# A change to a kernel

A Trainium2 kernel in Tile. Each change is traced through the code before it is run; then its result is given, and at the end why.

## The inputs

From the reference program:

~~~python
D_MODEL = 1024
BATCH = 1
SEQ = 256
DEPTH = 4
N_MIXERS = 3
PLE_DIM = 256
D_FF = 2816
EPS = 1e-6
HG_HEADS = 8
HG_DK = D_MODEL // HG_HEADS
HG_DV = D_MODEL // HG_HEADS
HG_CHUNK = 64
ML_HEADS = 4
ML_DQK = D_MODEL // 2 // ML_HEADS
ML_DV = D_MODEL // ML_HEADS
ML_CHUNK = 64
ML_GATE_CAP = 15.0
SW_HEADS = 16
SW_KV_HEADS = 4
SW_GROUP = SW_HEADS // SW_KV_HEADS
SW_HD = 64
WINDOW = 128
SW_BLOCK = 128
N_A = (DEPTH + 2) // 3
N_B = (DEPTH + 1) // 3
N_C = DEPTH // 3
kernel_name = "hybrid_hgrn2_mlstm_swa_macaron"
_drawn_inputs = setup_inputs
def setup_inputs(seed: int = 0) -> dict:
    key = jax.random.key(seed)
    ks = jax.random.split(key, 24)
    f32 = jnp.float32
    def nrm(k, shape, fan_in):
        return jax.random.normal(k, shape, f32) * (fan_in ** -0.5)
    D = D_MODEL
    b_if = jnp.concatenate([
        0.1 * jax.random.normal(ks[11], (N_B, ML_HEADS), f32),
        jnp.linspace(3.0, 6.0, ML_HEADS, dtype=f32)[None, :] + 0.1 * jax.random.normal(ks[12], (N_B, ML_HEADS), f32),
    ], axis=-1)
    return {
        "x": jax.random.normal(ks[0], (BATCH, SEQ, D), f32),
        "p": jax.random.normal(ks[1], (DEPTH, BATCH, SEQ, PLE_DIM), f32),
        "norm_gains": 1.0 + 0.02 * jax.random.normal(ks[2], (DEPTH, 4, D), f32),
        "w_ffn_gu": nrm(ks[3], (DEPTH, 2, D, 2 * D_FF), D),
        "w_ffn_down": nrm(ks[4], (DEPTH, 2, D_FF, D), D_FF),
        "w_ple_gate": nrm(ks[5], (DEPTH, D, D), D),
        "w_ple_proj": nrm(ks[6], (DEPTH, PLE_DIM, D), PLE_DIM),
        "hg_lower_bounds": 0.5 * jax.random.normal(ks[7], (DEPTH, D), f32),
        "hg_w_in": nrm(ks[8], (N_A, D, 4 * D), D),
        "hg_g_norm": 1.0 + 0.02 * jax.random.normal(ks[9], (N_A, HG_DV), f32),
        "hg_w_out": nrm(ks[10], (N_A, D, D), D),
        "ml_w_qkvo": nrm(ks[13], (N_B, D, 2 * ML_HEADS * ML_DQK + 2 * D), D),
        "ml_w_if": nrm(ks[14], (N_B, D, 2 * ML_HEADS), D),
        "ml_b_if": b_if,
        "ml_norm": 1.0 + 0.02 * jax.random.normal(ks[15], (N_B, D), f32),
        "ml_w_out": nrm(ks[16], (N_B, D, D), D),
        "sw_w_qkv": nrm(ks[17], (N_C, D, (SW_HEADS + 2 * SW_KV_HEADS) * SW_HD), D),
        "sw_q_norm": 1.0 + 0.02 * jax.random.normal(ks[18], (N_C, SW_HD), f32),
        "sw_k_norm": 1.0 + 0.02 * jax.random.normal(ks[19], (N_C, SW_HD), f32),
        "sw_sinks": 0.5 * jax.random.normal(ks[20], (N_C, SW_HEADS), f32),
        "sw_w_o": nrm(ks[21], (N_C, SW_HEADS * SW_HD, D), SW_HEADS * SW_HD),
    }
def setup_inputs(seed=0):
    import zlib
    import numpy as np
    out = dict(_drawn_inputs(seed))
    spreads = {}
    factors = {'hg_lower_bounds': 2.838,
     'hg_g_norm': 4.099,
     'ml_norm': 7.529,
     'sw_q_norm': 8.0,
     'sw_k_norm': 8.0,
     'sw_sinks': 200.0}
    for name, (base, spread) in spreads.items():
        noise = np.random.default_rng([zlib.crc32(name.encode()), seed]).standard_normal(out[name].shape)
        drawn = base * np.exp(spread * noise) if base else spread * noise
        out[name] = __import__('jax').numpy.asarray(drawn.astype(out[name].dtype))
    for name, factor in factors.items():
        out[name] = (out[name] * factor).astype(out[name].dtype)
    return out
~~~

## The kernel

This version passes the check below. Parts that the changes do not touch are left out, as marked.

~~~python
from collections import deque
from contextlib import ExitStack
import numpy as np
import concourse.bass as bass
import concourse.tile as tile
from concourse import mybir
from concourse.masks import make_identity
F32 = mybir.dt.float32
F32R = mybir.dt.float32r
I32 = mybir.dt.int32
AF = mybir.ActivationFunctionType
ALU = mybir.AluOpType
AX = mybir.AxisListType
PSUM = bass.MemoryType.PSUM
P = 128
D = 1024
T = 256
NT = T // P
KT = D // P
DEPTH = 4
FF = 2816
FT = FF // P
PLE = 256
EPS = 1e-6
U = 1024
# ... lines 26 to 31 left out
SLAB = 1028
# ... lines 33 to 35 left out
ML_H, ML_DV = 4, 256
ML_CAP = 15.0
SW_H, SW_G, SW_D = 16, 4, 64
AHEAD = 3
K_WAIT, Q_WAIT = 1, 0
# ... lines 41 to 65 stand in the diff
                pairs(name, idx, hf * 512, range(k, k + 2))
    def full(name, idx, c, nk=KT):
        for k in range(nk):
# ... lines 69 to 87 stand in the diff
        else:
            pairs("sw_w_qkv", j, D, range(KT))
            for g in range(SW_H // SW_G):
                for k0 in (0, 4):
                    plan.append([("sw_w_qkv", j, k, [(g * 256, 256)]) for k in range(k0, k0 + 4)])
# ... lines 93 to 99 stand in the diff
        self.tc, self.nc, self.a = tc, tc.nc, a
        pool = lambda name, bufs=1, **kw: ctx.enter_context(tc.tile_pool(name=name, bufs=bufs, **kw))
        self.const = pool("const")
        self.wraw = pool("wraw", 4)
        self.wh = pool("wh", 6)
        self.wl = pool("wl", 6)
# ... lines 106 to 114 stand in the diff
        self.n_unit = 0
        self.raw = None
        self.n_name = 0
    def nm(self, s):
        self.n_name += 1
        return f"{s}_{self.n_name}"
    def slab(self, dtype=F32, w=1024):
        return self.act.tile([P, SLAB], dtype, tag="slab", name=self.nm("slab"), bufs=12)[:, :w]
# ... lines 123 to 135 stand in the diff
    def advance(self):
        while self.bg:
            try:
                return next(self.bg[0]) or 1.0 / self.rate
            except StopIteration:
                self.bg.popleft()
        self.credit = 0.0
        return 0.0
    def tick(self, w=1.0):
        self.credit += w
        while self.credit > 1e-6:
            self.credit = self.credit - self.advance() if self.bg else 0.0
    def settle(self, gen=None):
        done = gen if callable(gen) else lambda: gen not in self.bg
        while not (done() if gen is not None else not self.bg):
            assert self.bg
            self.advance()
    def unit(self):
        while self.n_unit < len(self.plan) and len(self.units) <= AHEAD_UNITS:
            self.units.append(self.make_unit())
        return self.units.popleft()
    def make_unit(self):
# ... lines 158 to 160 left out
        if n % 2 == 0:
            self.raw = self.wraw.tile([P, 2, U], F32, tag="wraw", name=self.nm("wraw"))
            src = self.a["w_all"][n // 2].rearrange("p (u c) -> p u c", u=2)
            if n == 0:
                for i in range(2):
                    c = slice(i * 512, (i + 1) * 512)
                    nc.sync.dma_start(out=self.raw[:, 0, c], in_=src[:, 0, c])
                    nc.sync.dma_start(out=self.h[0][:, i * T:(i + 1) * T], in_=self.a["xT"][0, :, i])
                self.load_x(1)
# ... lines 170 to 183 stand in the diff
            for i, (_, idx, k, _) in enumerate(segs):
                c = slice(i * w, (i + 1) * w)
                o = self.col_of["ml_norm"] + idx[0] * KT + k
                self.split_scaled(wh[:, c], wl[:, c], raw[:, c], self.cols[:, o:o + 1])
        elif n == 0:
            self.split(wh[:, :512], wl[:, :512], raw[:, :512])
            self.push(0)
# ... lines 191 to 198 stand in the diff
        self.nc.vector.tensor_tensor(out=lo, in0=src, in1=hi.bitcast(F32), op=ALU.subtract)
    def split_scaled(self, hi, lo, src, scale):
        self.nc.scalar.activation(hi, src, AF.Copy, scale=scale)
        self.nc.vector.scalar_tensor_tensor(out=lo, in0=src, scalar=scale, in1=hi.bitcast(F32),
                                            op0=ALU.mult, op1=ALU.subtract)
    def mm_w(self, ps, w, c, x, first, last, opens):
        (wh, wl), (xh, xl) = w, x
        mm = self.nc.tensor.matmul
        cs = slice(c, c + P)
        mm(ps, wh[:, cs], xh, start=first and opens, stop=False, skip_group_check=True)
        mm(ps, wh[:, cs], xl, start=False, stop=False, skip_group_check=True)
        mm(ps, wl[:, cs], xh, start=False, stop=last, skip_group_check=True)
    def mm_x(self, ps, w, c, n, x, t, first, last):
        (wh, wl), (xh, xl) = w, x
        mm = self.nc.tensor.matmul
        cs, ts = slice(c, c + n), slice(t * P, (t + 1) * P)
# ... lines 215 to 241 stand in the diff
            for i in range(per):
# ... lines 243 to 251 stand in the diff
        self.gains = c.tile([P, DEPTH * N_GAIN * KT], F32, name="gains")
        nc.scalar.dma_start(out=self.gains, in_=a["gains"])
        ncol = a["cols"].shape[1]
        self.cols = c.tile([P, ncol], F32, name="cols")
        nc.scalar.dma_start(out=self.cols, in_=a["cols"])
# ... lines 257 to 262 left out
    def load_x(self, j):
        self.nc.sync.dma_start(out=self.two(self.h[j]), in_=self.a["xT"][j])
    def gain(self, l, i):
        o = (l * N_GAIN + i) * KT
        return self.gains[:, o:o + KT]
# ... lines 268 to 279 stand in the diff
        nc.gpsimd.tensor_tensor(out=out, in0=out, in1=self.mhalf[:, :w], op=ALU.pow)
    def end_norm(self):
        rc = self.small([P, NT], "rc", 2)
        rb = self.small([P, T], "rb", 2)
        return self.x, rc, rb, self.later(self.norm_steps(rc, rb))
    def norm_steps(self, rc, rb):
        nc = self.nc
        ss = self.small([P, T], "ss", 2)
        for j in range(4):
            sq = self.s512("sq")
            nc.scalar.activation(sq, self.h[j], AF.Square)
            for i in range(2):
                s = sq[:, i * T:(i + 1) * T]
                if i:
                    nc.vector.tensor_tensor(out=ss, in0=ss if j else sq[:, :T], in1=s, op=ALU.add)
                elif j:
                    nc.vector.tensor_tensor(out=ss, in0=ss, in1=s, op=ALU.add)
            yield W_SQ
        yield W_SS
        ps = self.misc()
        for t in range(NT):
            nc.tensor.matmul(ps[:, t:t + 1], ss[:, t * P:(t + 1) * P], self.ones, start=True, stop=True)
        self.rsqrt_mean(rc, ps[:, :NT], D, NT)
        yield W_RC
        pb = self.misc()
        for t in range(NT):
            nc.tensor.matmul(pb[:, t * P:(t + 1) * P], rc[:, t:t + 1].broadcast_to([P, P]), self.ident,
                             start=True, stop=True)
        nc.scalar.copy(out=rb, in_=pb[:, :T])
    @staticmethod
    def two(ap):
        return ap.rearrange("p (k t) -> p k t", k=2)
    @staticmethod
    def bc(rb, n=2):
        return rb.rearrange("p (o t) -> p o t", o=1).broadcast_to([P, n, T])
# ... lines 315 to 351 stand in the diff
                w = self.unit()
                for i in range(2):
                    for c in range(4):
                        self.mm_w(banks[2 * hf + c // 2][:, (c % 2) * T:(c % 2 + 1) * T], w, i * 512 + c * P,
                                  src[i], k0 + i == 0, k0 + i == KT - 1, c % 2 == 0)
                    self.tick(0.5)
                if k0 == KT - 2:
                    for j in (2 * hf, 2 * hf + 1):
                        nc.vector.tensor_tensor(out=self.h[j], in0=banks[j], in1=self.h[j], op=ALU.add)
                        self.push(j)
    def ple_proj(self, l):
        nc = self.nc
        pt = self.small([P, 512], "pt", 1)
        nc.sync.dma_start(out=pt, in_=self.a["pT"][:, l * 512:(l + 1) * 512])
        ph = self.xs.tile([P, 512], F32R, tag="ph", name=self.nm("ph"), bufs=1)
        pl = self.xs.tile([P, 512], F32R, tag="pl", name=self.nm("pl"), bufs=1)
        self.split(ph, pl, pt)
        pk = [(ph[:, k * T:(k + 1) * T], pl[:, k * T:(k + 1) * T]) for k in range(2)]
        banks = self.gemm_cols(pk)
        self.pw = []
        for i, b in enumerate(banks):
            if i % 2 == 0:
                sl = self.act.tile([P, U], F32, tag="pw", name=self.nm("pw"), bufs=2)
            w = sl[:, (i % 2) * 512:(i % 2 + 1) * 512]
            nc.scalar.copy(out=w, in_=b)
            self.pw.append(w)
    def ple(self, l):
        nc = self.nc
        x, rc, rb, norm = self.end_norm()
# ... lines 381 to 416 stand in the diff
        self.rsqrt_mean(ro, ss, hd, heads)
        nc.vector.tensor_tensor(out=o, in0=o, in1=gate, op=ALU.mult)
        o3 = o.rearrange("p (h d) -> p h d", d=hd)
        nc.vector.tensor_tensor(out=o3, in0=o3,
                                in1=ro.rearrange("p (h o) -> p h o", o=1).broadcast_to([P, heads, hd]), op=ALU.mult)
    def turn(self, o, oh, ol, t, scale=None):
        nc = self.nc
        ps = self.misc()
# ... lines 425 to 429 left out
        if scale is None:
            self.split(hi, lo, src)
        else:
            self.split_scaled(hi, lo, src, scale)
    def feature_tile(self, outs):
        each = [(w, tile) for w, tiles in outs for tile in tiles]
        def get(k):
            self.settle(each[k][0])
            return each[k][1]
        return get
    @staticmethod
    def tiles(oh, ol):
        return [(oh[:, i * T:(i + 1) * T], ol[:, i * T:(i + 1) * T]) for i in range(4)]
    def hg_setup(self):
# ... lines 444 to 458 left out
        for l in range(1, DEPTH):
            nc.vector.tensor_tensor(out=cum[:, :, l:l + 1], in0=cum[:, :, l - 1:l], in1=e[:, :, l:l + 1], op=ALU.add)
# ... lines 461 to 465 left out
        nc.vector.tensor_scalar(out=self.omlb, in0=self.lb, scalar1=-1.0, scalar2=1.0, op0=ALU.mult, op1=ALU.add)
# ... lines 467 to 482 left out
                                    compare_op=ALU.is_ge, fill=0.0)
    def hgrn(self, l):
        nc = self.nc
        x, rc, rb, norm = self.end_norm()
        gn = self.cols[:, self.col_of["hg_g_norm"] + l // 3:][:, :1]
# ... lines 488 to 501 stand in the diff
                nc.vector.tensor_scalar(out=g[:, s], in0=g[:, s], scalar1=om, scalar2=self.lb[:, l, hh:hh + 1],
                                        op0=ALU.mult, op1=ALU.add)
                nc.scalar.activation(k[:, s], k[:, s], AF.Copy, scale=om)
            nc.scalar.activation(q, q, AF.Silu)
            return g, k, q, f
        def level(hg, ks, qs, m):
            heads = slice(hg * 4, hg * 4 + 4)
            if m >= 32:
                kc = self.s512("kc")
                split = lambda x: x.rearrange("p (b h i) -> p b h i", h=2, i=m)
                nc.scalar.copy(out=kc.rearrange("p (b i) -> p b i", i=m), in_=split(ks)[:, :, 0, :])
                ps = self.misc()
                for i in range(4):
                    nc.tensor.matmul(ps[:, i * P:(i + 1) * P], kc[:, i * P:(i + 1) * P],
                                     split(qs[:, i * T:(i + 1) * T])[:, :, 1, :], start=True, stop=True)
                src = ps.rearrange("p (h t) -> p h t", t=P)
                for b in range(T // (2 * m)):
                    t, r = divmod(2 * m * b, P)
                    dst = A[t].rearrange("p (h t) -> p h t", t=P)[r:r + m, heads, r + m:r + 2 * m]
                    nc.scalar.copy(out=dst, in_=src[b * m:(b + 1) * m, :, b * m:(b + 1) * m])
                return
            for t in range(NT):
                ps = self.misc()
                for i in range(4):
                    c = slice(i * T + t * P, i * T + (t + 1) * P)
# ... lines 527 to 530 left out
        def levels(hg, part):
            g, k, q, e = part
            mul = lambda out, a, b: nc.vector.tensor_tensor(out=out, in0=a, in1=b, op=ALU.mult)
            col = lambda ap: ap.rearrange("p (b o) -> p b o", o=1)
            gq, kq, qq = (x.rearrange("p (b i) -> p b i", i=4) for x in (g, k, q))
            at = lambda x, i: x[:, :, i:i + 1]
            r1, r2, e3, r3 = (col(e[:, i * 256:(i + 1) * 256]) for i in range(4))
            nc.vector.reciprocal(out=e[:, :512].rearrange("p (i b) -> p b i", i=2), in_=gq[:, :, 1:3])
            mul(e3, at(gq, 2), at(gq, 3))
            nc.vector.reciprocal(out=r3, in_=e3)
            for i, a, b in ((0, at(gq, 1), r1), (2, r2, at(gq, 2)), (3, r3, e3)):
                mul(at(kq, i), at(kq, i), a)
                mul(at(qq, i), at(qq, i), b)
            level(hg, k, q, 2)
            yield
            tot = self.s512("tot")
            p01 = col(tot[:, 256:])
            mul(p01, at(gq, 0), at(gq, 1))
            mul(kq, kq, e3.broadcast_to([P, 256, 4]))
            mul(qq, qq, p01.broadcast_to([P, 256, 4]))
            mul(col(tot[:, :256]), p01, e3)
            m = 4
            while m < P:
                level(hg, k, q, m)
                nb = 1024 // (2 * m)
                t3 = tot[:, :2 * nb].rearrange("p (b h) -> p b h", h=2)
                for arr, half in ((q, 1), (k, 0)):
                    v = arr.rearrange("p (b h i) -> p b h i", h=2, i=m)[:, :, half, :]
                    mul(v, v, t3[:, :, 1 - half:2 - half].broadcast_to([P, nb, m]))
                if m < P // 2:
                    tot = self.s512("tot")
                    mul(col(tot[:, :nb]), t3[:, :, 0:1], t3[:, :, 1:2])
                m *= 2
                yield
            ps = self.misc()
            for i in range(4):
                c0 = i * T
                nc.tensor.matmul(ps[:, i * P:(i + 1) * P], k[:, c0:c0 + P], q[:, c0 + P:c0 + 2 * P],
                                 start=True, stop=True)
            nc.scalar.copy(out=A[2][:, hg * 512:(hg + 1) * 512], in_=ps)
            yield
# ... lines 572 to 578 stand in the diff
                    out = ps[:, i * P:(i + 1) * P]
                    if t == 0:
                        nc.tensor.matmul(out, A[0][:, c], v[0][:, c], start=True, stop=True)
                    else:
                        nc.tensor.matmul(out, A[2][:, c], v[0][:, c], start=True, stop=False)
                        nc.tensor.matmul(out, A[1][:, c], v[1][:, c], start=False, stop=True)
                o.append(self.s512("o"))
                nc.scalar.copy(out=o[t], in_=ps)
                sq = self.s512("sq")
                nc.scalar.activation(sq, ps, AF.Square)
                ss = self.small([P, 16], "oss", 2)[:, :4]
                nc.vector.tensor_reduce(out=ss, in_=sq.rearrange("p (h d) -> p h d", d=P), op=ALU.add, axis=AX.X)
                self.gate_mul(o[t], ss, gate[:, t * 512:(t + 1) * 512], 4, P)
                yield
# ... lines 593 to 604 stand in the diff
            s = self.slab()
            for n in range(2):
                nc.scalar.activation(s[:, n * 512:(n + 1) * 512], banks[t][n], AF.Copy, scale=rc[:, t:t + 1])
            v.append(s)
        outs = []
        self.rate = HG_RATE
        for hg in range(2):
            banks = self.gemm_rows(x, 512)
            gate = self.slab()
            for t in range(NT):
                nc.scalar.activation(gate[:, t * 512:(t + 1) * 512], banks[t][0], AF.Silu, scale=rc[:, t:t + 1])
            oh, ol = self.slab(F32R), self.slab(F32R)
            outs.append((self.later(outputs(hg, gate, oh, ol)), self.tiles(oh, ol)))
# ... lines 618 to 632 left out
    def mlstm(self, l):
        nc = self.nc
        j = l // 3
        x, rc, rb, norm = self.end_norm()
        E0, E1 = self.slab(), self.slab()
        cc = self.small([P, 20], "ccol", 1)
        W = ML_DV + 1
        def gates():
            wraw = self.small([P, KT * 8], "wif", 1)
            nc.sync.dma_start(out=wraw, in_=self.a["w_if"][j])
            wf, wh, wl = self.slab(), self.slab(F32R), self.slab(F32R)
            nc.vector.memset(wf, 0.0)
            dst = wf.rearrange("p (k a b) -> p k a b", k=KT, b=32)[:, :, 0:2, 0:4]
            src = wraw.rearrange("p (k a b) -> p k a b", k=KT, b=4)
            for a in range(2):
                nc.vector.tensor_copy(out=dst[:, :, a, :], in_=src[:, :, a, :])
            self.split(wh, wl, wf)
            z = self.slab()[:36, :T]
            nc.vector.memset(z, 0.0)
            bcol = self.cols[:, self.col_of["b_if"] + j:][:, :1]
# ... lines 653 to 661 stand in the diff
                nc.scalar.activation(z[rs], z[rs], AF.Tanh, scale=1.0 / ML_CAP, bias=b15[rs])
            rows = [self.slab() for _ in range(3)]
            ig, sp, lf, b, m, r = (rows[i // 4][0:4, (i % 4) * T:(i % 4 + 1) * T] for i in range(6))
            nc.vector.tensor_scalar(out=ig, in0=z[0:4], scalar1=ML_CAP, scalar2=None, op0=ALU.mult)
            nc.scalar.activation(sp, z[32:36], AF.Exp, scale=-ML_CAP)
            nc.scalar.activation(sp, sp, AF.Ln, bias=1.0)
            nc.vector.tensor_scalar(out=lf, in0=sp, scalar1=-1.0, scalar2=None, op0=ALU.mult)
            for t in range(NT):
                ts = slice(t * P, (t + 1) * P)
                nc.vector.tensor_tensor_scan(b[:, ts], lf[:, ts], self.zrow[:, ts], 0.0, ALU.add, ALU.add)
            nc.vector.tensor_tensor_scan(m, lf, ig, 0.0, ALU.add, ALU.max)
# ... lines 673 to 675 left out
            nc.vector.tensor_scalar(out=cr[:, T:T + P], in0=cr[:, 0:P], scalar1=b[:, P - 1:P], scalar2=None, op0=ALU.add)
            nc.scalar.activation(cr[:, T + P:], m, AF.Exp, scale=-1.0)
            for _ in range(4):
                yield
            pc = self.misc()
# ... lines 681 to 683 left out
            yield
            for hp in range(2):
                pr = self.misc()
# ... lines 687 to 713 left out
        def heads(g, hout):
            hss = [self.small([P, 16], "oss", 2) for _ in range(NT)]
            for t in range(NT):
                for i in range(2):
                    hh = 2 * g + i
                    ps = self.misc()
# ... lines 720 to 727 left out
                    nc.vector.scalar_tensor_tensor(out=den, in0=dcol, scalar=-1.0, in1=dcol,
                                                   op0=ALU.mult, op1=ALU.max)
# ... lines 730 to 733 left out
                    nc.scalar.activation(o, ps[:, :ML_DV], AF.Copy, scale=den)
                    sq = self.s512("sq")
                    nc.scalar.activation(sq[:, :ML_DV], o, AF.Square, accum_out=hss[t][:, i:i + 1])
                    yield
            return hss
        def finish(hout, hss, gate, oh, ol):
            for t in range(NT):
                o = hout[:, t * 512:(t + 1) * 512]
                self.gate_mul(o, hss[t][:, :2], gate[:, t * 512:(t + 1) * 512], 2, ML_DV)
# ... lines 743 to 756 stand in the diff
        for t in range(NT):
            s = self.slab(w=ML_H * W).rearrange("p (h w) -> p h w", w=W)
            nc.vector.memset(s[:, :, ML_DV:W], 1.0)
            for n in range(2):
                nc.scalar.activation(s[:, 2 * n:2 * n + 2, :ML_DV],
                                     banks[t][n].rearrange("p (h d) -> p h d", d=ML_DV), AF.Copy, scale=rc[:, t:t + 1])
            va.append(s)
        outs = []
        self.rate = ML_RATE
        for g in range(2):
            hout, gate = self.slab(), self.slab()
            oh, ol = self.slab(F32R), self.slab(F32R)
            def work(g=g, hout=hout, gate=gate, oh=oh, ol=ol):
                hss = yield from heads(g, hout)
                yield from finish(hout, hss, gate, oh, ol)
            w = work()
            if g == 0:
                self.later(w)
            banks = self.gemm_rows(x, 512)
            for t in range(NT):
                nc.scalar.activation(gate[:, t * 512:(t + 1) * 512], banks[t][0], AF.Sigmoid, scale=rc[:, t:t + 1])
            if g == 1:
                self.later(w)
            outs.append((w, self.tiles(oh, ol)))
# ... lines 781 to 812 left out
    def swa(self, l):
        nc = self.nc
        j = l // 3
        x, rc, rb, norm = self.end_norm()
# ... lines 817 to 861 left out
        def softmax(g, t):
            _, a, sa = qns[g]
            a, sa = a[:, 4 * t:4 * t + 4], sa[:, 4 * t:4 * t + 4]
            nk = P * (t + 1)
            per = 4 // (t + 1)
            s = self.slab()
            for i in range(4):
# ... lines 869 to 876 left out
                nc.vector.scalar_tensor_tensor(out=s[:, i * nk:(i + 1) * nk], in0=self.nd[:, T - nk:],
                                               scalar=sa[:, i:i + 1], in1=ps[:, c:c + nk], op0=ALU.mult, op1=ALU.add)
            st = self.small([P, 16], "st", 3)
            mx, nm, sm, es = (st[:, 4 * i:4 * i + 4] for i in range(4))
            s3 = s[:, :4 * nk].rearrange("p (h k) -> p h k", k=nk)
            sk = self.sinks[:, 4 * g:4 * g + 4]
            nc.vector.tensor_reduce(out=mx, in_=s3, op=ALU.max, axis=AX.X)
            nc.vector.tensor_tensor(out=mx, in0=mx, in1=a, op=ALU.mult)
            nc.vector.tensor_tensor(out=mx, in0=mx, in1=sk, op=ALU.max)
            nc.vector.tensor_scalar(out=nm, in0=mx, scalar1=-1.0, scalar2=None, op0=ALU.mult)
            nc.vector.tensor_tensor(out=es, in0=sk, in1=mx, op=ALU.subtract)
            for i in range(4):
                sl = s[:, i * nk:(i + 1) * nk]
                nc.scalar.activation(sl, sl, AF.Exp, scale=a[:, i:i + 1], bias=nm[:, i:i + 1],
                                     accum_out=sm[:, i:i + 1])
            nc.scalar.activation(es, es, AF.Exp)
            nc.vector.tensor_tensor(out=sm, in0=sm, in1=es, op=ALU.add)
            nc.vector.reciprocal(out=sm, in_=sm)
            for i in range(4):
                sl = s[:, i * nk:(i + 1) * nk]
                nc.vector.tensor_scalar(out=sl, in0=sl, scalar1=sm[:, i:i + 1], scalar2=None, op0=ALU.mult)
            return s
        def values(g, t, s):
            nk = P * (t + 1)
            pTs = []
            for b in range(t + 1):
                pp = self.misc()
                for i in range(4):
                    nc.tensor.transpose(pp[:, i * P:(i + 1) * P], s[:, i * nk + b * P:i * nk + (b + 1) * P], self.ident)
# ... lines 906 to 912 stand in the diff
                    nc.tensor.matmul(po[SW_D * par:SW_D * par + SW_D, :T], v[b][:, g * SW_D:(g + 1) * SW_D],
                                     p4[:, :, par, :], start=b == 0, stop=b == t)
            k = 2 * (g % 2)
            hi = oh[g // 2].rearrange("p (k t) -> p k t", t=T)[:, k:k + 2, t * P:(t + 1) * P]
            lo = ol[g // 2].rearrange("p (k t) -> p k t", t=T)[:, k:k + 2, t * P:(t + 1) * P]
            self.split(hi, lo, po[:, :T].rearrange("p (k q) -> p k q", k=2))
        qns, done = {}, set()
        def attend():
            todo = deque()
            for g in range(SW_H // SW_G):
                while g not in qns:
                    yield 0.25
                if Q_WAIT:
                    yield Q_WAIT
                yield from queries(g, qns[g][0])
                for t in range(NT):
                    todo.append((g, t, softmax(g, t)))
                    yield
                    if len(todo) > AHEAD:
                        yield from finish(*todo.popleft())
            while todo:
                yield from finish(*todo.popleft())
        def finish(g, t, s):
            yield from values(g, t, s)
            if t == NT - 1:
                done.add(g)
            yield
# ... lines 940 to 966 left out
    def run(self, col_of):
        self.col_of = col_of
        self.setup()
        self.start_norm(self.gain(0, 0))
        self.later(self.setups())
        for l, kind in enumerate(kinds()):
            self.ffn(l, 0)
            (self.hgrn, self.mlstm, self.swa)[kind](l)
            self.ffn(l, 1)
            self.ple(l)
# ... lines 977 to 980 left out
def lay_out(inp):
    inp = {k: np.asarray(v) for k, v in inp.items()}
    plan = weight_plan()
# ... lines 984 to 986 left out
        dst, at = w_all[n // 2, :, n % 2], 0
        for name, idx, k, cols in segs:
# ... lines 989 to 1003 left out
    cols, col_of, at = [], {}, 0
    def add(name, a):
        nonlocal at
        col_of[name] = at
        cols.append(np.asarray(a, np.float32))
        at += a.shape[1]
# ... lines 1010 to 1034 left out
~~~

## The check

Each version is built for the chip and then run in the instruction-level simulator with its race detector on. The run must end, and the outputs must be finite and agree with the reference within bounds. A version can fail by a data race, a semaphore race, a deadlock, NaN or inf, wrong values, a read of memory that it has not written, or a refusal by the build. The simulator fills memory that was never written with NaN and refuses most reads of bytes that still belong to an earlier tile. Tile gives a tile its slot at its first write; tiles of one tag take their slots in the order in which the code first writes them, while other ready work may be reordered; a deadlock over slots is found when the kernel is built.

## Change 1, to the kernel above

~~~diff
--- before.py
+++ after.py
@@ -41,25 +41,25 @@
 N_GAIN = 4
 def kinds():
     return [layer % 3 for layer in range(DEPTH)]
+def tile_order(n, nk, head):
+    return [(c, k) for k in range(nk) for c in range(head)] + [(c, k) for c in range(head, n) for k in range(nk)]
 def weight_plan():
     plan = []
+    def tiles(name, idx, cols, nk, head):
+        order = tile_order(len(cols), nk, head)
+        assert len(order) % 8 == 0
+        for i in range(0, len(order), 8):
+            plan.append([(name, idx, k, [(cols[c], P)]) for c, k in order[i:i + 8]])
+    def run(c0, n):
+        return [c0 + i * P for i in range(n)]
     def gu(l, f):
-        for j in range(0, FT, 4):
-            n = min(4, FT - j)
-            c0, w = j * P, n * P
-            cols = [(c0, w), (FF + c0, w)]
-            if n == 4:
-                for k in range(KT):
-                    plan.append([("w_ffn_gu", (l, f), k, cols)])
-            else:
-                for k in range(0, KT, 2):
-                    plan.append([("w_ffn_gu", (l, f), k, cols), ("w_ffn_gu", (l, f), k + 1, cols)])
+        cols = []
+        for j in range(0, FF, 2 * P):
+            cols += run(j, 2) + run(FF + j, 2)
+        tiles("w_ffn_gu", (l, f), cols, KT, 4)
     def pairs(name, idx, hf, ks):
         for k in ks[::2]:
             plan.append([(name, idx, k, [(hf, 512)]), (name, idx, k + 1, [(hf, 512)])])
-    def halves(name, idx, nk):
-        for hf in range(2):
-            pairs(name, idx, hf * 512, range(nk))
     def by_k(name, idx):
         for k in range(0, KT, 2):
             for hf in range(2):
@@ -69,19 +69,18 @@
             plan.append([(name, idx, k, [(c, U)])])
     def ffn(l, f):
         gu(l, f)
-        halves("w_ffn_down", (l, f), FT)
+        tiles("w_ffn_down", (l, f), run(0, KT), FT, 2)
     for l, kind in enumerate(kinds()):
         j = (l // 3,)
         ffn(l, 0)
         if kind == 0:
             for hg in range(2):
-                for k in range(KT):
-                    plan.append([("hg_w_in", j, k, [(D + hg * 512, 512), (hg * 512, 512)])])
+                tiles("hg_w_in", j, run(D + hg * 512, 4) + run(hg * 512, 4), KT, 4)
             full("hg_w_in", j, 2 * D)
             for hf in range(2):
                 pairs("hg_w_in", j, 3 * D + hf * 512, range(KT))
         elif kind == 1:
-            full("ml_w_qkvo", j, 0)
+            tiles("ml_w_qkvo", j, run(0, 8), KT, 4)
             full("ml_w_qkvo", j, D)
             for hf in range(2):
                 pairs("ml_w_qkvo", j, 2 * D + hf * 512, range(KT))
@@ -93,7 +92,7 @@
         full("w_ple_proj", (l,), 0, PLE // P)
         by_k(("hg_w_out", "ml_w_out", "sw_w_o")[kind], j)
         ffn(l, 1)
-        halves("w_ple_gate", (l,), KT)
+        tiles("w_ple_gate", (l,), run(0, KT), KT, 4)
     return plan
 class Kern:
     def __init__(self, ctx, tc, a):
@@ -106,9 +105,8 @@
         self.xs = pool("xs")
         self.act = pool("act")
         self.tmp = pool("tmp")
-        self.acc = pool("acc", 5, space=PSUM)
+        self.acc = pool("acc", 3, space=PSUM)
         self.mis = pool("mis", 2, space=PSUM)
-        self.out = pool("out", 1, space=PSUM)
         self.bg = deque()
         self.rate, self.credit = 1, 0.0
         self.plan, self.units = weight_plan(), deque()
@@ -123,13 +121,14 @@
     def small(self, shape, tag, bufs=2, dtype=F32):
         return self.tmp.tile(shape, dtype, tag=tag, name=self.nm(tag), bufs=bufs)
     def s512(self, name):
-        return self.tmp.tile([P, 512], F32, tag="s512", name=self.nm(name), bufs=6)
-    def bank(self):
-        return self.acc.tile([P, 512], F32, tag="acc", name=self.nm("acc"))
+        return self.tmp.tile([P, 512], F32, tag="s512", name=self.nm(name), bufs=7)
+    def pair(self):
+        return self.acc.tile([P, 1024], F32, tag="acc", name=self.nm("acc"))
+    def banks(self, n):
+        ps = [self.pair() for _ in range(n // 2)]
+        return [ps[i // 2][:, (i % 2) * 512:(i % 2 + 1) * 512] for i in range(n)]
     def misc(self):
         return self.mis.tile([P, 512], F32, tag="mis", name=self.nm("mis"))
-    def obank(self):
-        return self.out.tile([P, 512], F32, tag="out", name=self.nm("out"))
     def later(self, gen):
         self.bg.append(gen)
         return gen
@@ -170,14 +169,14 @@
                 nc.sync.dma_start(out=self.raw[:, 1, :], in_=src[:, 1, :])
             elif n < 8:
                 for i in range(2):
+                    if n == 2:
+                        self.load_x(2 + i)
                     nc.sync.dma_start(out=self.raw[:, i, :], in_=src[:, i, :])
-                if n < 6:
-                    self.load_x(1 + n // 2)
             else:
                 nc.sync.dma_start(out=self.raw, in_=src)
         raw = self.raw[:, n % 2, :]
-        wh = self.wh.tile([P, U], F32R, tag="wh", name=self.nm("wh"))
-        wl = self.wl.tile([P, U], F32R, tag="wl", name=self.nm("wl"))
+        wh = self.wh.tile([P, SLAB], F32R, tag="wh", name=self.nm("wh"))[:, :U]
+        wl = self.wl.tile([P, SLAB], F32R, tag="wl", name=self.nm("wl"))[:, :U]
         segs = self.plan[n]
         if segs[0][0] == "ml_w_out":
             w = U // len(segs)
@@ -191,8 +190,8 @@
             self.split(wh[:, 512:], wl[:, 512:], raw[:, 512:])
         else:
             self.split(wh, wl, raw)
-        if n in (1, 3, 5):
-            self.push(1 + n // 2)
+        if n in (1, 2, 3):
+            self.push(n)
         return wh, wl
     def split(self, hi, lo, src):
         self.nc.scalar.copy(out=hi, in_=src)
@@ -215,27 +214,47 @@
         mm(ps, xh[:, ts], wh[:, cs], start=first, stop=False, skip_group_check=True)
         mm(ps, xh[:, ts], wl[:, cs], start=False, stop=False, skip_group_check=True)
         mm(ps, xl[:, ts], wh[:, cs], start=False, stop=last, skip_group_check=True)
-    def gemm_cols(self, x, ncol=U):
+    def mm_t(self, ps, w, c, x, first, last):
+        wh, wl = w
+        mm = self.nc.tensor.matmul
+        cs = slice(c, c + P)
+        mm(ps, wh[:, cs], x, start=first, stop=False, skip_group_check=True)
+        mm(ps[:, T:], wl[:, cs], x[:, :T], start=False, stop=last, skip_group_check=True)
+    def gemm_tiles(self, x, n, head, done):
         nk = len(x)
-        banks = [self.bank() for _ in range(ncol // 256)]
-        per = U // ncol
-        for k0 in range(0, nk, per):
+        ps = {}
+        for i, (c, k) in enumerate(tile_order(n, nk, head)):
+            if i % 8 == 0:
+                w = self.unit()
+            if c // 2 not in ps:
+                ps[c // 2] = self.pair()
+            p = ps[c // 2]
+            self.mm_t(p[:, (c % 2) * 512:(c % 2 + 1) * 512], w, (i % 8) * P, x[k], k == 0, k == nk - 1)
+            if k == nk - 1:
+                done(c, p)
+            self.tick(0.125)
+    def fold(self, ps, out, c=0, n=2):
+        nc = self.nc
+        p4 = ps.rearrange("p (c h t) -> p c h t", c=2, h=2)[:, c:c + n]
+        o3 = out.rearrange("p (c t) -> p c t", t=T)
+        nc.scalar.copy(out=o3, in_=p4[:, :, 1, :])
+        nc.vector.tensor_tensor(out=o3, in0=p4[:, :, 0, :], in1=o3, op=ALU.add)
+        return out
+    def gemm_cols(self, x):
+        nk = len(x)
+        banks = self.banks(4)
+        for k in range(nk):
             w = self.unit()
-            for i in range(per):
-                k = k0 + i
-                for c in range(ncol // P):
-                    self.mm_w(banks[c // 2][:, (c % 2) * T:(c % 2 + 1) * T], w, i * ncol + c * P, x[k],
-                              k == 0, k == nk - 1, c % 2 == 0)
-                self.tick(1.0 / per)
+            for c in range(U // P):
+                self.mm_w(banks[c // 2][:, (c % 2) * T:(c % 2 + 1) * T], w, c * P, x[k],
+                          k == 0, k == nk - 1, c % 2 == 0)
+            self.tick()
         return banks
     def gemm_rows(self, x, ncol=U):
         nk = len(x)
-        if ncol == 256:
-            b = self.bank()
-            banks = [[b[:, t * 256:(t + 1) * 256]] for t in range(NT)]
-        else:
-            banks = [[self.bank() for _ in range(ncol // 512)] for _ in range(NT)]
         w = min(ncol, 512)
+        banks = self.banks(NT * ncol // w)
+        banks = [[b[:, :w] for b in banks[t * (ncol // w):(t + 1) * (ncol // w)]] for t in range(NT)]
         per = U // ncol
         for k0 in range(0, nk, per):
             u = self.unit()
@@ -243,9 +262,12 @@
                 k = k0 + i
                 for t in range(NT):
                     for n, b in enumerate(banks[t]):
-                        self.mm_x(b, u, i * ncol + n * w, w, x[k], t, k == 0 and (w == 512 or t == 0), k == nk - 1)
+                        self.mm_x(b, u, i * ncol + n * w, w, self.parts(x[k]), t, k == 0, k == nk - 1)
                 self.tick(1.0 / per)
         return banks
+    @staticmethod
+    def parts(x):
+        return x[:, :T], x[:, T:]
     def setup(self):
         nc, c, a = self.nc, self.const, self.a
         self.h = [c.tile([P, 512], F32, tag=f"h{j}", name=f"h{j}") for j in range(4)]
@@ -268,12 +290,11 @@
     def start_norm(self, gain):
         self.x, self.next_gain = [None] * KT, gain
     def push(self, j):
-        xh = self.xs.tile([P, 512], F32R, tag="xh", name=self.nm("xh"), bufs=6)
-        xl = self.xs.tile([P, 512], F32R, tag="xl", name=self.nm("xl"), bufs=6)
+        x = self.xs.tile([P, SLAB], F32R, tag="x", name=self.nm("x"), bufs=6)
         for i in range(2):
-            s, k = slice(i * T, (i + 1) * T), 2 * j + i
-            self.x[k] = (xh[:, s], xl[:, s])
-            self.split_scaled(*self.x[k], self.h[j][:, s], self.next_gain[:, k:k + 1])
+            k = 2 * j + i
+            self.x[k] = x[:, i * 512:(i + 1) * 512]
+            self.split_scaled(*self.parts(self.x[k]), self.h[j][:, i * T:(i + 1) * T], self.next_gain[:, k:k + 1])
     def rsqrt_mean(self, out, src, n, w):
         nc = self.nc
         nc.vector.tensor_scalar(out=out, in0=src, scalar1=1.0 / n, scalar2=EPS, op0=ALU.mult, op1=ALU.add)
@@ -315,37 +336,51 @@
     def ffn(self, l, f):
         nc = self.nc
         x, rc, rb, norm = self.end_norm()
-        aT = []
-        for j in range(0, FT, 4):
-            n = min(4, FT - j)
-            banks = self.gemm_cols(x, 2 * n * P)
-            self.settle(norm)
-            ah, al = self.slab(F32R), self.slab(F32R)
-            for i in range(n // 2):
-                g, u = banks[i], banks[n // 2 + i]
-                gs = self.s512("gs")
-                nc.vector.tensor_tensor(out=self.two(gs), in0=self.two(g), in1=self.bc(rb), op=ALU.mult)
-                nc.scalar.activation(gs, gs, AF.Silu)
-                nc.vector.tensor_tensor(out=gs, in0=gs, in1=u, op=ALU.mult)
-                s = slice(i * 512, (i + 1) * 512)
-                self.split(ah[:, s], al[:, s], gs)
-            for i in range(n):
-                s = slice(i * T, (i + 1) * T)
-                aT.append((ah[:, s], al[:, s]))
+        aT = [None] * FT
+        todo = deque()
+        def gate(j, g, u):
+            nc.vector.tensor_tensor(out=self.two(g), in0=self.two(g), in1=self.bc(rb), op=ALU.mult)
+            nc.scalar.activation(g, g, AF.Silu)
+            nc.vector.tensor_tensor(out=g, in0=g, in1=u, op=ALU.mult)
+            s = self.slab(F32R)
+            s4 = s.rearrange("p (c h t) -> p c h t", c=2, h=2)
+            self.split(s4[:, :, 0, :], s4[:, :, 1, :], self.two(g))
+            for i in range(2):
+                aT[2 * j + i] = s[:, i * 512:(i + 1) * 512]
+        def flush():
+            while todo:
+                gate(*todo.popleft())
+        def gated(c, ps):
+            if c % 2 == 0:
+                return
+            j = c // 4
+            t = self.fold(ps, self.s512("gu"))
+            if c % 4 == 1:
+                self.g = t
+                return
+            todo.append((j, self.g, t))
+            if len(todo) > 1:
+                self.settle(norm)
+            if norm not in self.bg:
+                flush()
+        self.gemm_tiles(x, 2 * FT, 4, gated)
+        self.settle(norm)
+        flush()
         self.start_norm(self.gain(l, 2 * f + 1))
-        for hf in range(2):
-            banks = self.gemm_cols(aT, 512)
-            for i, b in enumerate(banks):
-                j = 2 * hf + i
-                y = self.s512("y")
-                nc.vector.tensor_tensor(out=self.two(y), in0=self.two(b), in1=self.bc(rb), op=ALU.mult)
-                nc.vector.scalar_tensor_tensor(out=self.h[j], in0=y, scalar=0.5, in1=self.h[j],
-                                               op0=ALU.mult, op1=ALU.add)
-                self.push(j)
+        def added(c, ps):
+            if c % 2 == 0:
+                return
+            j = c // 2
+            y = self.fold(ps, self.s512("y"))
+            nc.vector.tensor_tensor(out=self.two(y), in0=self.two(y), in1=self.bc(rb), op=ALU.mult)
+            nc.vector.scalar_tensor_tensor(out=self.h[j], in0=y, scalar=0.5, in1=self.h[j],
+                                           op0=ALU.mult, op1=ALU.add)
+            self.push(j)
+        self.gemm_tiles(aT, KT, 2, added)
     def out_proj(self, l, oT):
         nc = self.nc
         self.start_norm(self.gain(l, 2))
-        banks = [self.bank() for _ in range(4)]
+        banks = self.banks(4)
         for k0 in range(0, KT, 2):
             src = [oT(k0), oT(k0 + 1)]
             for hf in range(2):
@@ -381,36 +416,34 @@
         last = l == DEPTH - 1
         if not last:
             self.start_norm(self.gain(l + 1, 0))
-        def add(j, b, i, n):
+        def add(j, gs, i, n):
             s = slice(i * T, (i + n) * T)
-            gs = self.s512("gs")[:, :n * T]
             k3 = lambda ap: ap.rearrange("p (k t) -> p k t", t=T)
-            nc.vector.tensor_tensor(out=k3(gs), in0=k3(b[:, s]), in1=self.bc(rb, n), op=ALU.mult)
+            nc.vector.tensor_tensor(out=k3(gs), in0=k3(gs), in1=self.bc(rb, n), op=ALU.mult)
             nc.scalar.activation(gs, gs, AF.Sigmoid)
             nc.vector.tensor_tensor(out=gs, in0=gs, in1=self.pw[j][:, s], op=ALU.mult)
             nc.vector.tensor_tensor(out=self.h[j][:, s], in0=gs, in1=self.h[j][:, s], op=ALU.add)
             if last:
                 nc.sync.dma_start(out=self.a["out"][j][:, i:i + n], in_=k3(self.h[j][:, s]))
-        def finish(hf, banks):
-            for i, b in enumerate(banks):
-                add(2 * hf + i, b, 0, 2)
+        todo = deque()
+        def flush():
+            while todo:
+                j, gs = todo.popleft()
+                add(j, gs, 0, 2)
                 if not last:
-                    self.push(2 * hf + i)
-            yield
-        for hf in range(2):
-            if last and hf:
-                self.settle(done)
-                units = [self.unit() for _ in range(0, KT, 2)]
-                for c in range(4):
-                    if c % 2 == 0:
-                        b = self.bank()
-                    for k in range(KT):
-                        self.mm_w(b[:, (c % 2) * T:(c % 2 + 1) * T], units[k // 2], (k % 2) * 512 + c * P, x[k],
-                                  k == 0, k == KT - 1, c % 2 == 0)
-                    add(2 + c // 2, b, c % 2, 1)
-                continue
-            done = self.later(finish(hf, self.gemm_cols(x, 512)))
-        self.settle(done)
+                    self.push(j)
+        def gated(c, ps):
+            if last and c >= KT - 2:
+                self.settle(norm)
+                flush()
+                add(c // 2, self.fold(ps, self.s512("gs")[:, :T], c % 2, 1), c % 2, 1)
+            elif c % 2:
+                todo.append((c // 2, self.fold(ps, self.s512("gs"))))
+                if norm not in self.bg:
+                    flush()
+        self.gemm_tiles(x, KT, 4, gated)
+        self.settle(norm)
+        flush()
     def gate_mul(self, o, ss, gate, heads, hd):
         nc = self.nc
         ro = self.small([P, 16], "ro", 2)[:, :heads]
@@ -488,14 +521,20 @@
         A = [self.slab() for _ in range(3)]
         for t in range(NT):
             nc.gpsimd.memset(A[t], 0.0)
-        def gates(hg, banks):
-            g, k, q, f = [self.slab() for _ in range(4)]
-            for i in range(2):
-                s = slice(i * 512, (i + 1) * 512)
-                nc.vector.tensor_tensor(out=self.two(f[:, s]), in0=self.two(banks[i]), in1=self.bc(rb), op=ALU.mult)
-                nc.vector.tensor_tensor(out=self.two(q[:, s]), in0=self.two(banks[2 + i]), in1=self.bc(rb), op=ALU.mult)
-                nc.scalar.activation(g[:, s], f[:, s], AF.Sigmoid)
-                nc.scalar.activation(k[:, s], f[:, s], AF.Sigmoid, scale=-1.0)
+        def project():
+            f, q = self.slab(), self.slab()
+            def done(c, ps):
+                if c % 2:
+                    self.fold(ps, (f, q)[c // 4][:, (c // 2 % 2) * 512:][:, :512])
+            self.gemm_tiles(x, KT, 4, done)
+            return f, q
+        def gates(hg, f, q):
+            g, k = self.slab(), self.slab()
+            for x in (f, q):
+                x4 = x.rearrange("p (k t) -> p k t", t=T)
+                nc.vector.tensor_tensor(out=x4, in0=x4, in1=self.bc(rb, 4), op=ALU.mult)
+            nc.scalar.activation(g, f, AF.Sigmoid)
+            nc.scalar.activation(k, f, AF.Sigmoid, scale=-1.0)
             for i in range(4):
                 s, hh = slice(i * T, (i + 1) * T), hg * 4 + i
                 om = self.omlb[:, l, hh:hh + 1]
@@ -572,7 +611,7 @@
         def outputs(hg, gate, oh, ol):
             o = []
             for t in range(NT):
-                ps = self.obank()
+                ps = self.misc()
                 for i in range(4):
                     hh = hg * 4 + i
                     c = slice(hh * P, (hh + 1) * P)
@@ -593,12 +632,12 @@
             for t in range(NT):
                 self.turn(o[t], oh, ol, t, gn)
                 yield
-        banks = self.gemm_cols(x)
+        fq = project()
         self.settle(norm)
         self.rate = FQ_RATE
-        self.later(levels(0, gates(0, banks)))
-        banks = self.gemm_cols(x)
-        self.later(levels(1, gates(1, banks)))
+        self.later(levels(0, gates(0, *fq)))
+        fq = project()
+        self.later(levels(1, gates(1, *fq)))
         banks = self.gemm_rows(x)
         v = []
         for t in range(NT):
@@ -653,9 +692,9 @@
             b15 = self.small([P, 1], "b15", 1)
             nc.vector.tensor_scalar(out=b15, in0=bcol, scalar1=1.0 / ML_CAP, scalar2=None, op0=ALU.mult)
             yield
-            pg = self.obank()
+            pg = self.misc()
             for k in range(KT):
-                self.mm_w(pg[:, :T], (wh, wl), k * P, x[k], k == 0, k == KT - 1, True)
+                self.mm_w(pg[:, :T], (wh, wl), k * P, self.parts(x[k]), k == 0, k == KT - 1, True)
             for r in (0, 32):
                 rs = slice(r, r + 4)
                 nc.vector.tensor_tensor(out=z[rs], in0=pg[rs, :T], in1=rb[rs], op=ALU.mult)
@@ -743,14 +782,15 @@
                 self.turn(o, oh, ol, t)
                 yield
         gw = self.later(gates())
-        banks = self.gemm_cols(x)
+        q, k = self.slab(), self.slab()
+        def done(c, ps):
+            if c % 2:
+                self.fold(ps, (q, k)[c // 4][:, (c // 2 % 2) * 512:][:, :512])
+        self.gemm_tiles(x, KT, 4, done)
         self.settle(norm)
-        q, k = self.slab(), self.slab()
-        for i in range(2):
-            s = slice(i * 512, (i + 1) * 512)
-            nc.vector.tensor_tensor(out=self.two(q[:, s]), in0=self.two(banks[i]), in1=self.bc(rb), op=ALU.mult)
-            nc.vector.scalar_tensor_tensor(out=self.two(k[:, s]), in0=self.two(banks[2 + i]), scalar=float(P) ** -0.5,
-                                           in1=self.bc(rb), op0=ALU.mult, op1=ALU.mult)
+        for y, by in ((q, 1.0), (k, float(P) ** -0.5)):
+            y4 = y.rearrange("p (k t) -> p k t", t=T)
+            nc.vector.scalar_tensor_tensor(out=y4, in0=y4, scalar=by, in1=self.bc(rb, 4), op0=ALU.mult, op1=ALU.mult)
         self.later(scores(q, k))
         banks = self.gemm_rows(x)
         va = []
@@ -906,7 +946,7 @@
                 pTs.append(self.s512("pT"))
                 nc.scalar.copy(out=pTs[b], in_=pp)
             yield
-            po = self.obank()
+            po = self.misc()
             for b in range(t + 1):
                 p4 = pTs[b].rearrange("p (a c q) -> p a c q", a=2, c=2)
                 for par in range(2):
~~~

### Trace

1. Hunks in order.
 - `weight_plan`: `gu`, down, hgrn f/q, mLSTM q/k and the PLE gate are laid out in 128-column tiles by `tile_order`.
 - Pools: `acc` goes from 5 one-bank to 3 two-bank tiles; `out` is removed and `obank` callers take `misc`.
 - `s512` goes from 6 to 7 slots; `wh`/`wl` are padded to `SLAB`.
 - `make_unit`: x loads and pushes come earlier.
 - `mm_t`, `gemm_tiles`, `fold` are new; `gemm_cols` and `gemm_rows` are reshaped.
 - `push`: one "x" tile holds hi and lo side by side (6 slots).
 - `ffn`, `out_proj`, `ple`, `hgrn`, `mlstm`, `values`: callers change.

2. Plan against consumption. `gu` has 11 steps of 4 columns, so 44 columns; 44·8 = 352 tiles = 44 units. Down has 8·22 = 176 = 22 units. The others have 8·8 = 64 = 8 units. The assert on `% 8` holds everywhere. `gemm_tiles` calls the same `tile_order(n, nk, head)` with (44, 8, 4), (8, 22, 2) and (8, 8, 4), matching the plan. Down's head part has 44 tiles, ending in the middle of unit 5; `i % 8` indexes through that. The lines in `lay_out` that place segments are partly left out; the visible `dst, at` and `for name, idx, k, cols in segs` take the unchanged segment format.

3. PSUM space. A pair is 1024 fp32 = 4 KiB = 2 banks; three make 6, `mis` makes 2, total 8. `banks(4)` takes two pairs. `gemm_rows` takes 2·1024//512 = 4 banks for U, 2 for 512, and 2 for 256, with `b[:, :w]` cut to 256. It fits exactly.

4. Are the accumulation groups right? `mm_t` first writes 512 columns of one bank, with `start=first`, so at k=0 the PSUM page's `first_mm` clears that bank and all 512 columns are set. Then `wl` times `x[:, :T]` goes to `ps[:, T:]` without start and adds. Column c owns bank c%2 of its pair, so interleaving four columns in the head opens four groups in four banks. After k=7 the lower half holds wh·xh and the upper half wh·xl + wl·xh, which is `mm_w`'s sum once folded. `stop` on the last instruction covers only the upper half; the Trainium skill says of PSUM that `last_mm` has no effect, and `skip_group_check=True` is passed. The old group with `w == 256` shared a bank; now each t has its own, so `k == 0` is a correct start.

5. `fold`. `scalar.copy` moves half 1 to SBUF, then VectorE adds half 0 from PSUM and the SBUF tile: only one PSUM input. The add depends on the copy through `o3`, so ScalarE and VectorE do not read the bank together. The last-layer call at c=6 reads bank 0 of a pair while TensorE writes bank 1 for c=7: different banks, so no collision. Its shapes are `p4[:, 0:1]` against a 256-wide output with c=1; at c=7 they are `p4[:, 1:2]`. These agree.

6. First trips of `ffn(0,0)`. Unit u in the head uses x[2u] and x[2u+1], produced by push(u). push(0) is in `n == 0`, and `if n in (1, 2, 3): self.push(n)` gives the others. Are h loaded? h[1] at n=0, h[2] and h[3] at n=2, before push(2). h[0] comes in two DMAs at n=0. `norm_steps` reads h[2], h[3] in later steps; these loads are emitted no later than before (the old h[3] load came at n=4). Closed.

7. `gated`. c=1 folds gates into `self.g`; c=3 folds ups and appends (0, g, t). c=7 makes `todo` length 2, so `settle(norm)` runs and then `flush`. Live s512 tiles: 4, leaving 3 for norm's `sq`, whose code uses one per step. `settle` finishes generators ahead of norm too; at the start these are `setups`, whose lines are mostly left out, so nothing is concluded on their s512 use. `norm not in self.bg` is true only after the pop, which follows the `rb` copy, so `gate` never reads an unwritten `rb`. At c=43, j=10 fills aT[20], aT[21]; all 22 are set before the down product. Scaling: g gets rb, u does not, and `y` gets rb afterwards, as in the removed lines.

8. Slab slots in ffn: 11 tiles against the former 12 (6 groups of ah and al). `s4` puts hi in [0:256] and lo in [256:512] of each 512 block, which is what `mm_t` and `parts` read.

9. "x" slots in `ple`. Four old x tiles are read to the last tile of c=7. If the norm is done early, push(0) and push(1) fill slots 5 and 6 and push(2), at c=5, asks for a seventh while c=6 and c=7 still read all four old ones. Is it a cycle? push(2) waits for an old x release, which waits for the c=7 matmuls (x[0]'s last read is the first tile of unit 7). Those need units 6 and 7 and one acc pair. Pair 3 reuses pair 0's slot, freed by the c=1 fold. The units' splits write tags `wh` and `wl`, and read `raw`; none reads the new x. Whether they are emitted before push(2) depends on `AHEAD_UNITS`, left out; if they come later they are of another tag, and other ready work may pass a waiting first write. push(3) comes after c=7 and follows push(2) in tag order. The fold at c=7 needs an s512 slot: gs of j=0..2 free after `add`, which precedes push and needs no x. No cycle is found.

10. `ple` without early norm: `todo` holds up to 4 gs tiles plus `sq` in 7 slots; `settle(norm); flush()` ends it. The last layer settles at c=6 and flushes j=0..2 in order. `self.push` writes the fresh `self.x` list, while the local `x` keeps the old one. Closed.

11. hgrn. c=1, 3 fill f, c=5, 7 fill q; the plan is D+hg·512 first, then hg·512. Slabs: A 3, f, q, g, k make 7; the second f, q, g, k make 11, as before. The second f and q are written at counts 8 and 9, fewer than were live at that point formerly after `gates(1)`. The tuple `(g, k, q, f)` is still returned, f is scaled before both sigmoids, and f and q are fully written by the folds.

12. mlstm. q and k are folded, then scaled in place by rb and P^-0.5, after `settle(norm)`. `gates` in the background now takes `self.parts(x[k])`, a tuple of 256-wide views, as `mm_w` needs. q and k take slots earlier than before, but their folds read nothing that `gates` writes.

13. `misc` for `obank`. `outputs`, `gates` and `values` each write their tile and read it out in the same step, so no tile waits on a third `mis` slot. In `values`, `pp` is copied to `pTs` before `po`.

14. Remaining callers. `gemm_cols(pk)` still gets tuples with nk=2 and two U-wide units. `out_proj` keeps tuples through `mm_w`. `swa` lines with `gemm_rows` are left out; the plan for it is unchanged. SBUF grows by about 2.6 KiB (2048 for s512, under 600 for padding); the total cannot be formed.

15. Forecast. No certain fault is found. The riskiest new access is push(2) in `ple` onto old x slots; it closes because the c=6 and c=7 tiles need only `self.unit()` weights and a pair freed by the earlier fold. The residual risks are a slot deadlock there and the unseen SBUF total. A pass is the forecast.

Verdict before the run: it passes the check (chance of passing: 73 in 100).

### Result

The version passed the check. It also gave the right result on a Trainium2 chip.

## Why change 1 passed

A near version deadlocked:

~~~text
DeadlockException: Deadlock detected!
Tile pt_1821_11889 (needed by I-11890, InstDMACopy from kernel.py::398) is waiting for a slot of tag 'pt' of pool 'tmp' (bufs=1); all of that tag's slots are held by pt_1125_7355.
Tile sq_70_566 (needed by I-567, InstActivation from kernel.py::311) is waiting for a slot of tag 's512' of pool 'tmp' (bufs=7); all of that tag's slots are held by gu_27_231, gu_28_238, gu_35_325, gu_42_371, gu_49_427, gu_56_473, gu_66_556.
Tile ph_1126_7357 (needed by I-7359, InstTensorCopy from kernel.py::197) is waiting for a slot of tag 'ph' of pool 'xs' (bufs=1); all of that tag's slots are held by ph_423_2820.
[cut]
~~~

From that version to this one:

~~~diff
--- before.py
+++ after.py
@@ -360,4 +360,6 @@
                 return
             todo.append((j, self.g, t))
+            if len(todo) > 1:
+                self.settle(norm)
             if norm not in self.bg:
                 flush()
~~~

The place where it could most easily break is `gated` in `ffn`. Each `self.fold(ps, self.s512("gu"))` holds an s512 slot until `gate` reads it, and `gate` needs `rb`, which the background norm writes last. The norm's `sq` also needs s512 slots, of which there are seven.

The lines `if len(todo) > 1:` / `self.settle(norm)` cap the wait. At c=7 four folded tiles are live (c=1, 3, 5, 7), so `sq` can take one of three free slots. The norm then ends, and `flush` emits the gates that release the four. From then on `norm not in self.bg` flushes at each pair of folds.

The near version lacks those two lines, and `setups` stands ahead of the first norm in `self.bg`. Its message shows `gu_27_231` to `gu_66_556` holding all seven slots and `sq_70_566` waiting. Recounting two units per further odd column, those are the folds of c=1 to c=13. The readers that would free them need `rb`, hence `sq`: a cycle. The waits on `pt` and `ph` are likely consequences. The rule, slots taken in code order at first write, comes from the checker's terms; the cycle comes from the code and message.

The trace in hindsight. The forecast was right. Step 7 decided it: at c=7 `todo` reaches length 2, `settle(norm)` runs with four s512 tiles live and three left. That is the count which the near version breaks. Step 15 ranked the x slots of `push(2)` in `ple` as riskiest; no run shows that place failing.

Step 7 left open the s512 use of `setups`, step 9 rested on `AHEAD_UNITS` and on reordering, step 2 on `lay_out`, and step 14 on an unseen SBUF total. The build and run settle these doubts for this version: it fits, no slot cycle arises, and the values agree, on the chip as well.

To carry over. When results are queued until a background step finishes, count the slots of a shared tag that the queue can hold before that step's own last write of the tag. Check that a line forces the step to finish before the queue takes them all.
